# A change to a kernel

A Trainium2 kernel in raw Bass. Each change is traced through the code before it is run; then its result is given, and at the end why.

## The inputs

From the reference program:

~~~python
D_MODEL = 1024
BATCH = 1
SEQ = 2048
DEPTH = 1
DEC_BATCH = 8
DEC_SEQ = 4
PAST_LEN = 16384
PAGE_SIZE = 128
W_A = D_MODEL // 2
HGRN_EXPAND = 128
H_A = W_A // HGRN_EXPAND
DK = HGRN_EXPAND
DV = W_A // H_A
CHUNK = 32
W_B = D_MODEL // 2
POOL_WINDOWS = (2, 4, 8, 16)
N_POOL_GROUPS = len(POOL_WINDOWS)
G_B = W_B // N_POOL_GROUPS
POOL_BUF = max(POOL_WINDOWS) - 1
D_IN = 4 * W_A + 2 * W_B + 2 * D_MODEL
EPS = 1e-6
kernel_name = 'hgrn2_pool_gated_hybrid_step'
_drawn_inputs = setup_inputs
def setup_inputs(seed: int = 0) -> dict:
    key = jax.random.key(seed)
    ks = jax.random.split(key, 14)
    nrm = lambda k, s: jax.random.normal(k, s, jnp.float32)
    return {
        'x_prompt': nrm(ks[0], (BATCH, SEQ, D_MODEL)),
        'x_sample': nrm(ks[1], (DEC_BATCH, DEC_SEQ, D_MODEL)),
        'state_hgrn': 0.5 * nrm(ks[2], (DEPTH, DEC_BATCH, H_A, DK, DV)),
        'state_pool': nrm(ks[3], (DEPTH, DEC_BATCH, POOL_BUF, W_B)),
        'norm_g': 1.0 + 0.02 * nrm(ks[4], (DEPTH, D_MODEL)),
        'w_in': nrm(ks[5], (DEPTH, D_MODEL, D_IN)) * D_MODEL ** -0.5,
        'lb_logits': 0.1 * nrm(ks[6], (DEPTH + 1, W_A)),
        'hgrn_norm_g': 1.0 + 0.02 * nrm(ks[7], (DEPTH, DV)),
        'w_proj_a': nrm(ks[8], (DEPTH, W_A, D_MODEL)) * W_A ** -0.5,
        'w_pool': nrm(ks[9], (DEPTH, N_POOL_GROUPS, G_B, G_B)) * G_B ** -0.5,
        'pool_scale': 1.0 + 0.1 * nrm(ks[10], (DEPTH, W_B)),
        'w_proj_b': nrm(ks[11], (DEPTH, W_B, D_MODEL)) * W_B ** -0.5,
        'w_out': nrm(ks[12], (DEPTH, D_MODEL, D_MODEL)) * D_MODEL ** -0.5,
        'final_norm_g': 1.0 + 0.02 * nrm(ks[13], (D_MODEL,)),
    }
def setup_inputs(seed=0):
    import zlib
    import numpy as np
    out = dict(_drawn_inputs(seed))
    spreads = {}
    factors = {}
    for name, (base, spread) in spreads.items():
        noise = np.random.default_rng([zlib.crc32(name.encode()), seed]).standard_normal(out[name].shape)
        drawn = base * np.exp(spread * noise) if base else spread * noise
        out[name] = __import__('jax').numpy.asarray(drawn.astype(out[name].dtype))
    for name, factor in factors.items():
        out[name] = (out[name] * factor).astype(out[name].dtype)
    return out
~~~

## The kernel

This version passes the check below. Parts that the changes do not touch are left out, as marked.

~~~python
from contextlib import ExitStack
import numpy as np
import concourse.bass as bass
from concourse import mybir
F32 = mybir.dt.float32
F32R = mybir.dt.float32r
U32 = mybir.dt.uint32
ALU = mybir.AluOpType
ACT = mybir.ActivationFunctionType
P = 128
D = 1024
KD = D // P
SEQ = 2048
NB, NT = 8, 4
SAMPLE = NB * NT
T = 416
TILES = (SEQ + SAMPLE) // T
H = 4
G = 4
CHUNK = 32
NG = 3
PT = T - SAMPLE
BUF = 15
WINDOWS = (2, 4, 8, 16)
EPS = 1e-6
QSCALE = float(P) ** -0.5
RAW = 2
RING = 4
AHEAD = RING - 1
EARLY = 4
FIRST = EARLY + 2
UNITS = [(kind, h) for h in range(H) for kind in "fqig"]
# ... lines 33 to 38 left out
NU = len(UNITS)
SLOT = {u: s for s, u in enumerate(UNITS)}
ACCS = []
for _kind, _i in UNITS:
    ACCS += [("ya", _i), ("yb", _i)] if _kind == "y" else [(_kind, _i)]
NA = len(ACCS)
ACC = {a: n for n, a in enumerate(ACCS)}
NZ = 4
LAST_ACC = [ACC[("yb", i)] if kind == "y" else ACC[(kind, i)] for kind, i in UNITS]
MIX_SLOT = {22: 0, 23: 1, 25: 2, 26: 3}
MEANS_SPLIT = {19 + 2 * g: g for g in range(G)}
XSQ_SLOT = {28 + 2 * k: k for k in range(KD)}
XNORM = 46
H_SLOT = {47 + k: k for k in range(KD)}
SCALED = [(kind, i) for kind, i in UNITS if kind in ("f", "q", "g", "b", "ma", "mb")]
# ... lines 54 to 63 left out
        B4_USES.append(("xssq", 0))
B5_USES.append(("yssq", 0))
C_NG, C_GN, C_PS, C_FG, C_LB = 0, 8, 9, 13, 21
C_N = 29
Y_ORDER = [k for _, k in sorted([(4 * h + 13, h) for h in range(H)]
                                + [(s + 0.5, 4 + g) for s, g in MIX_SLOT.items()])]
MASKS = 26
ZEROED = 9
LN_EXP = "natural_log_exp_and_others"
LB_STEPS = 8
KJ = 4
DQ, DG, DR0, DR1, DK, C_FAC = 0, 4, 5, 8, 10, 14
POOL_OUT = 3
RC_FIRST = G + 1
YNORM = 4
def step_kernel(nc, xT, w_all, consts, w_pool, s_in, buf_in, yT, sp_out, pp_out, ss_out, ps_out):
    with ExitStack() as ctx:
        start = (int(nc.sbuf_base) + 63) // 64 * 64
        top = [start]
        def put(name, shape, dt=F32, at=None, parts=P):
            size = 4 * int(np.prod(shape))
            if at is None:
                at = top[0]
                top[0] += (size + 31) // 32 * 32
            return nc.alloc_sbuf_tensor_at(name, [parts, *shape], dt, offset=at)
        def region(size):
            at = top[0]
            top[0] += (size + 31) // 32 * 32
            return at
        B = 4 * T
        BS = (B + 255) // 256 * 256
        def begin_at(offset):
            top[0] += (offset - top[0]) % 256
# ... lines 97 to 104 left out
        def pad(name, shape):
            assert 4 * int(np.prod(shape)) <= BS - B
            return put(name, shape, F32, pads.pop())
# ... lines 108 to 144 left out
        ysq = [put(f"ysq{i}", [T], F32, r3 + i * B) for i in range(2)]
        yacc = put("yacc", [T], F32, r3 + 6 * B)
        yrs = put("yrs", [T], F32, r3 + 8 * B)
# ... lines 148 to 152 left out
        sqh = put("sqh", [T], F32R, sqh_at)
        sql = {n: put(f"sql_{n}", [T], F32R, at) for n, at in (("head", hg[names.index("osq")]), ("x", xacc_at),
                                                               ("y", r3 + 6 * B))}
        xrs = xsq[0]
        xr_at = region(KD * B)
        xres = put("xres", [KD, T], F32, xr_at)
# ... lines 159 to 181 left out
        EXT = BUF + T
# ... lines 183 to 190 left out
        cst = pad("cst", [C_N])
# ... lines 192 to 197 left out
        ones_r = put("ones_r", [P], F32R)
        ident = put("ident", [P])
        lb = pad("lb", [8, H])
        eps_t = pad("eps_t", [1])
# ... lines 202 to 205 left out
        Z = [ctx.enter_context(nc.psum_tensor(f"Z{i}", [P, 512], F32)) for i in range(NZ)]
        B4, B5, B6, B7 = [ctx.enter_context(nc.psum_tensor(f"B{i}", [P, 512], F32)) for i in range(4, 8)]
        def sem(name):
            return ctx.enter_context(nc.semaphore(name))
# ... lines 210 to 216 left out
        acc_done, tv_done, tk_done, sc_done = sem("acc_done"), sem("tv_done"), sem("tk_done"), sem("sc_done")
        p_done, o_done, ssq_done, mix_done = sem("p_done"), sem("o_done"), sem("ssq_done"), sem("mix_done")
        xssq_done, yssq_done = sem("xssq_done"), sem("yssq_done")
        whi_made, sq_made, sg_made, sb_made = sem("whi_made"), sem("sq_made"), sem("sg_made"), sem("sb_made")
        logf_made, exp_made, osq_made, rst_made = sem("logf_made"), sem("exp_made"), sem("osq_made"), sem("rst_made")
        xsq_made, xrs_made, hhi_made = sem("xsq_made"), sem("xrs_made"), sem("hhi_made")
        yhi_made, mhi_made, ysq_made, yrs_made = sem("yhi_made"), sem("mhi_made"), sem("ysq_made"), sem("yrs_made")
        lbe_made = sem("lbe_made")
        wlo_made, kin_made, b_made, d_made = sem("wlo_made"), sem("kin_made"), sem("b_made"), sem("d_made")
        q_made, s_made, s0_copied, og_made = sem("q_made"), sem("s_made"), sem("s0_copied"), sem("og_made")
        t1_made, ylo_made, rc_used, pooled_made = sem("t1_made"), sem("ylo_made"), sem("rc_used"), sem("pooled_made")
        hist_kept, ybm_made, mlo_made = sem("hist_kept"), sem("ybm_made"), sem("mlo_made")
        h32_made, hlo_made, y_made, vms_made = sem("h32_made"), sem("hlo_made"), sem("y_made"), sem("vms_made")
        lb_made, zeroed, ptmp_made = sem("lb_made"), sem("zeroed"), sem("ptmp_made")
        wph_made, wplo_made, pmh_made, pml_made = sem("wph_made"), sem("wplo_made"), sem("pmh_made"), sem("pml_made")
        x0_summed, gained, scaled = sem("x0_summed"), sem("gained"), sem("scaled")
        kj_made, dq_made, ktm_made, vtm_made = sem("kj_made"), sem("dq_made"), sem("ktm_made"), sem("vtm_made")
        ssplit, xsplit, ysplit = sem("ssplit"), sem("xsplit"), sem("ysplit")
        ssplit_hi, xsplit_hi, ysplit_hi = sem("ssplit_hi"), sem("xsplit_hi"), sem("ysplit_hi")
        k_made, win_made, merged = sem("k_made"), sem("win_made"), sem("merged")
        xacc_made, yacc_made, masks = sem("xacc_made"), sem("yacc_made"), sem("masks")
        y_made_pool = sem("y_made_pool")
        z_read = [sem(f"z_read{i}") for i in range(NZ)]
        b4_read, b5_read = sem("b4_read"), sem("b5_read")
        def first(t):
            return isinstance(t, int) and t == 0
        def rows(g, j):
            r = 3 - j if g == 1 else j
            return slice(r * CHUNK, (r + 1) * CHUNK)
        def nth(t, per, i):
            return t * per + (i + 1)
        def acc_ready(t, kind, i):
            return nth(t, NA, ACC[(kind, i)])
        def z_bank(kind, i):
            return Z[ACC[(kind, i)] % NZ]
        def z_sem(kind, i):
            return z_read[ACC[(kind, i)] % NZ]
        def z_done(t, kind, i):
            return nth(t, NA // NZ, ACC[(kind, i)] // NZ)
        def b4_done(t, use, h):
            return nth(t, len(B4_USES), B4_USES.index((use, h))) + 1
        def b5_done(t, use, h):
            return nth(t, len(B5_USES), B5_USES.index((use, h)))
        def raw(t, n):
            return wraw0[n - RAW] if first(t) and RAW <= n < EARLY else wraw[n % RAW]
        def raw_landed(engine, t, n):
            if first(t) and n < RAW:
                engine.wait_ge(w_landed[n], 16)
            elif first(t) and n < EARLY:
                engine.wait_ge(w0_landed[n - RAW], 16)
            else:
                engine.wait_ge(w_landed[n % RAW], 16 * (t * (NU // RAW) + n // RAW))
        def s_value(t, last, h, i):
            return t * 4 * H + h * (NG + NB if last else 4) + i + 1
        def p_value(t, last, h, i):
            return t * H + h * (3 if last else 1) + i + 1
        def win_value(t, last, g, level, sample=False):
            before = sum(range(1, g + 1)) * (2 if last else 1)
            return t * 10 + before + (2 * level + sample if last else level) + 1
        def pooled_value(t, last, g):
            return t * G + g + 1
        block = ctx.enter_context(nc.Block())
        @block.sync
        def _(sp):
            for i in range(4):
                sp.dma_start(xin[:, 2 * i:2 * i + 2, :], xT[0, :, 2 * i:2 * i + 2, :]).then_inc(x0_landed[i], 16)
                if i == 0:
                    sp.dma_start(cst[:], consts).then_inc(cst_landed, 16)
                if i < RAW:
                    sp.dma_start(wraw[i][:], w_all[i]).then_inc(w_landed[i], 16)
# ... lines 287 to 292 left out
            def tile(t, last):
                for s in range(NU):
# ... lines 295 to 317 left out
                            sp.dma_start(s0[h][:], s_in[h + 2]).then_inc(s0_landed[h], 16)
                    if s == 32:
                        if last:
                            sp.wait_ge(snew_stored, 16 * H)
                        else:
                            sp.wait_ge(y_stored, t * 16)
                        sp.dma_start(xres[:], xT[t]).then_inc(xres_landed, 16)
                if last:
                    sp.dma_start(sp_out, carry[:]).then_inc(ends_stored, 16)
                    sp.wait_ge(ybm_made, nth(t, G, G - 1))
                    sp.dma_start(pp_out, ext[:, :, PT:PT + BUF]).then_inc(ends_stored, 16)
                    sp.dma_start(ps_out, exts[:, :, :, NT:NT + BUF]).then_inc(ends_stored, 16)
                    parts = [(POOL_OUT, POOL_OUT + 2), (0, 2), (POOL_OUT + 2, KD - 1), (KD - 1, KD), (2, POOL_OUT)]
                    for lo, hi in parts:
                        if hi <= POOL_OUT:
                            sp.wait_ge(y_made_pool, hi)
                        else:
                            sp.wait_ge(y_made, t * KD + hi - POOL_OUT)
                        sp.dma_start(yT[t, :, lo:hi, :], xres[:, lo:hi, :]).then_inc(y_stored, 16)
                    sp.wait_ge(ends_stored, 48)
                    sp.wait_ge(snew_stored, 16 * H)
                    sp.wait_ge(y_stored, 16 * (TILES - 1 + len(parts)))
            def y_store(t):
                sp.wait_ge(y_made, nth(t, KD, KD - 1))
                sp.dma_start(yT[t], xres[:]).then_inc(y_stored, 16)
            tile(0, False)
            with sp.Fori(1, TILES - 1) as t:
                tile(t, False)
            tile(TILES - 1, True)
        @block.tensor
        def _(pe):
            def three(out, parts, k_rhs, first, final):
                (wh, wl), (xh, xl) = parts, k_rhs
                pe.matmul(out, wh, xh, start=first, stop=False)
                pe.matmul(out, wh, xl, start=False, stop=False)
                return pe.matmul(out, wl, xh, start=False, stop=final)
            def small(t, last, s):
                for h in range(H):
                    base = 4 * h
                    if s == base + 12:
                        pe.wait_ge(ssplit, nth(t, H, h))
                        pe.wait_ge(b4_read, b4_done(t, "ssq", h) - 1)
                        sum_squares(B4, "head").then_inc(ssq_done, 1)
                    if s == base + 6:
                        pe.wait_ge(z_sem("i", h), z_done(t, "i", h))
                        if not h:
                            pe.wait_ge(ybm_made, t * G)
                        elif last:
                            pe.wait_ge(s_made, s_value(t, last, h - 1, NG + NB - 1))
# ... lines 367 to 369 left out
                    if s == base + 7:
                        pe.wait_ge(kj_made, nth(t, KJ * H, KJ * h + KJ - 1))
                        if not h:
                            pe.wait_ge(ybm_made, t * G)
                        elif last:
                            pe.wait_ge(s_made, s_value(t, last, h - 1, NG + 3))
# ... lines 376 to 391 left out
                        pe.matmul(B4[0:SAMPLE, PT:T], e2[:, PT:T], e1[:, PT:T], start=True,
                                  stop=True).then_inc(sc_done, 1)
                    if s == base + 8:
                        pe.wait_ge(ktm_made, nth(t, H, h))
# ... lines 396 to 398 left out
                        if not last:
                            mm = pe.matmul(B6[:, 3 * P:4 * P], ktm[:, 3, :], vtm[:, 3, :], start=True, stop=True)
                        mm.then_inc(p_done, 1)
                        if last:
                            pe.wait_ge(vms_made, 2 * h + 1)
# ... lines 404 to 410 left out
                if s in MIX_SLOT:
# ... lines 412 to 418 left out
                    else:
                        pe.wait_ge(ybm_made, nth(t, G, g - 2))
                    three((B6, B7)[g % 2][:, 0:T], (wph[:, g, :], wplo[:, g, :]),
                          (pooled_hi[g % 2][:], pooled_lo[g % 2][:]), True, True).then_inc(mix_done, 1)
                if s == XNORM and not last:
                    pe.wait_ge(b4_read, b4_done(t, "xssq", 0) - 1)
                    pe.wait_ge(xsplit, t + 1)
                    sum_squares(B4, "x").then_inc(xssq_done, 1)
                if s == YNORM and not first(t):
                    y_squares(t - 1, False)
            def transposes(bank, src, done, rest):
                for g in range(NG):
                    pe.transpose(bank[:, g * P:(g + 1) * P], src[:, g * P:(g + 1) * P], ident[:])
                pe.transpose(bank[0:SAMPLE, 3 * P:4 * P], rest[:, PT:T], ident[:]).then_inc(done, 1)
            def sample_products(bank, v):
                pe.matmul(bank[:], ktm[:, 3, :], v[:], start=True, stop=True).then_inc(p_done, 1)
            def y_squares(t, last):
                pe.wait_ge(ysplit, t + 1)
                pe.wait_ge(b5_read, b5_done(t, "yssq", 0) - 1)
                mm = sum_squares(B5, "y", not last)
                if last:
                    pe.wait_ge(ysq_made, nth(t, KD, KD - 1))
                    mm = pe.matmul(B5[:, 0:T], ones_r[:].bitcast(F32), ysq[(KD - 1) % 2][:], start=False, stop=True)
                mm.then_inc(yssq_done, 1)
            def sum_squares(bank, what, final=True):
                pe.matmul(bank[:, 0:T], ones_r[:], sqh[:], start=True, stop=False)
                return pe.matmul(bank[:, 0:T], ones_r[:], sql[what][:], start=False, stop=final)
            def outputs(t, last, h):
                pe.wait_ge(b4_read, b4_done(t, "scores", h))
                pe.wait_ge(b5_read, b5_done(t, "o", h) - 1)
                for g in range(3):
                    c = slice(g * P, (g + 1) * P)
                    pe.matmul(B5[:, c], vtm[:, g, :], at_sb[:, c], start=(g == 0), stop=False,
                              skip_group_check=True)
                a3 = ats[:] if last else at_sb[:, PT:T]
                pe.matmul(B5[:, PT:T], vtm[:, 3, :], a3, start=False, stop=False,
# ... lines 455 to 465 left out
                if last:
                    pe.wait_ge(s0_landed[h % 2], 16 * (h // 2 + 1))
                    for b in range(NB):
                        c = PT + b * NT
                        mm = pe.matmul(B5[:, c:c + NT], s0[h % 2][:, b, :], q2[h % 2][:, c:c + NT],
                                       start=False, stop=(b == NB - 1), skip_group_check=True)
                mm.then_inc(o_done, 1)
            def product(t, s, acc, blocks):
                opened(t, acc)
                out = Z[ACC[acc] % NZ][:, 0:T]
                for i, (k, hi, lo, ready, value) in enumerate(blocks):
                    if ready is not None:
                        pe.wait_ge(ready, value)
                    mm = part(s, out, k, hi, lo, i == 0, i == len(blocks) - 1)
                mm.then_inc(acc_done, 1)
            def opened(t, acc):
                n = ACC[acc]
                pe.wait_ge(z_read[n % NZ], t * (NA // NZ) + n // NZ)
            def part(s, out, k, hi, lo, first, final):
                c = slice(k * P, (k + 1) * P)
                return three(out, (whi[s % RING][:, c], wlo[s % RING][:, c]), (hi[:], lo[:]), first, final)
# ... lines 487 to 496 left out
                        def ready(k):
                            return (ylo_made, nth(t, 8, Y_ORDER.index(k))) if i == 0 else (None, None)
# ... lines 499 to 521 left out
            def first_unit():
                out = Z[0][:, 0:T]
                pe.wait_ge(whi_made, 1)
                for k in range(KD):
                    c = slice(k * P, (k + 1) * P)
                    pe.wait_ge(hhi_made, k + 1)
                    pe.matmul(out, whi[0][:, c], hhi[k][:], start=(k == 0), stop=False)
                    pe.wait_ge(hlo_made, k + 1)
                    pe.matmul(out, whi[0][:, c], hlo[k][:], start=False, stop=False)
                    if k:
                        first_low(out, k - 1, False)
                first_low(out, KD - 1, True).then_inc(acc_done, 1)
            def first_low(out, k, final):
                if k == 0:
                    pe.wait_ge(wlo_made, 1)
                return pe.matmul(out, wlo[0][:, k * P:(k + 1) * P], hhi[k][:], start=False, stop=final)
            def x_squares():
                for i in range(2):
                    pe.wait_ge(x0_summed, KD - 3 + i)
                    mm = pe.matmul(B4[:, 0:T], ones_r[:].bitcast(F32), h0[i][:], start=(i == 0), stop=(i == 1))
                mm.then_inc(xssq_done, 1)
# ... lines 543 to 549 left out
        def _(act):
            def split(t, n):
                raw_landed(act, t, n)
                act.activation(whi[n % RING][:], raw(t, n)[:], ACT.Copy).then_inc(whi_made, 1)
            def x_square(t, k):
                if k == 0:
                    act.wait_ge(xin_landed, 16 * t + 16)
                if k >= 3:
                    act.wait_ge(xacc_made, nth(t, KD - 1, k - 3))
                act.activation(xacc[:] if k == 0 else xsq[k % 2][:], xin[:, k, :],
                               ACT.Square).then_inc(xsq_made, 1)
            def x_norm(value, out):
                act.wait_ge(xssq_done, value)
                act.activation(out[:], B4[:, 0:T], ACT.Ln, bias=eps_t[:], scale=1.0 / D).then_inc(b4_read, 1)
            def x_norm_exp(value, b4_value, out):
                act.wait_ge(b4_read, b4_value)
                act.activation(out[:], out[:], ACT.Exp, scale=-0.5).then_inc(xrs_made, 1)
            def h_hi(value, k):
                act.wait_ge(h32_made, (value - 2) * KD + k + 1)
                act.activation(hhi[k][:], h32[k % 2][:], ACT.Copy).then_inc(hhi_made, 1)
            def sigmoid(t, kind, i, out, done):
                if first(t):
                    act.wait_ge(scaled, SCALED.index((kind, i)) + 1)
                else:
                    act.wait_ge(acc_done, acc_ready(t, kind, i))
                act.activation(out[:], z_bank(kind, i)[:, 0:T], ACT.Sigmoid).then_inc(done, 1)
            def decays(t, last, h):
                act.wait_ge(z_sem("f", h), z_done(t, "f", h))
                act.activation(logf[:], sf[h % 2][:], ACT.Ln, bias=lb0[:, h:h + 1],
                               scale=oml[:, h:h + 1]).then_inc(logf_made, 1)
                act.wait_ge(b_made, nth(t, H, h))
                act.activation(e3[h % 2][:], bc[:], ACT.Exp).then_inc(exp_made, 1)
                act.wait_ge(d_made, nth(t, 2 * H, 2 * h))
                act.activation(e1[:], dd[:], ACT.Exp).then_inc(exp_made, 1)
                act.activation(e2[:], dd[:], ACT.Exp, scale=-1.0).then_inc(exp_made, 1)
                act.wait_ge(d_made, nth(t, 2 * H, 2 * h + 1))
                act.activation(e4[:], dl[:], ACT.Exp).then_inc(exp_made, 1)
            def head_norm(t, h):
                act.wait_ge(ssq_done, nth(t, H, h))
                act.activation(rst[:], B4[:, 0:T], ACT.Ln, bias=eps_t[:], scale=1.0 / P).then_inc(b4_read, 1)
                act.wait_ge(b4_read, b4_done(t, "ssq", h))
                act.activation(rst[:], rst[:], ACT.Exp, scale=-0.5).then_inc(rst_made, 1)
            def tile(t, last):
                for s in range(NU):
# ... lines 594 to 598 left out
                    for h in range(H):
# ... lines 600 to 617 left out
                        if s == 4 * h + 9:
                            act.wait_ge(o_done, nth(t, H, h))
                            act.activation(osq[:], B5[:, 0:T], ACT.Square).then_inc(osq_made, 1)
                            act.activation(o_sb[:], B5[:, 0:T], ACT.Copy).then_inc(b5_read, 1)
                        if s == 4 * h + 13:
                            act.wait_ge(og_made, nth(t, H, h))
# ... lines 624 to 632 left out
                    for g in range(G):
                        if s == 17 + 2 * g and not first(t):
                            act.wait_ge(acc_done, acc_ready(t, "u", g))
                            act.wait_ge(hist_kept, t * G)
                            z = z_bank("u", g)
# ... lines 638 to 661 left out
                    if s in MIX_SLOT:
                        g = MIX_SLOT[s]
                        act.wait_ge(ybm_made, nth(t, G, g))
                        act.activation(yhi[4 + g][:], bg[g % 3][:], ACT.Copy).then_inc(yhi_made, 1)
                    kind, j = UNITS[s - 1] if s else (None, 0)
# ... lines 667 to 672 left out
                    if s == XNORM and not last:
                        act.preload_act_table_set(LN_EXP)
                        x_norm(t + 2, xrs)
                        x_norm_exp(t + 2, b4_done(t, "xssq", 0), xrs)
                    if kind == "y":
                        act.wait_ge(merged, nth(t, KD, j))
                        act.activation(mhi[j][:], mA[j % 2][:], ACT.Copy).then_inc(mhi_made, 1)
                    if s in H_SLOT and not last:
                        h_hi(t + 2, H_SLOT[s])
                    if kind == "out":
                        y_square(t, j)
                if last:
                    y_square(t, KD - 1)
                    act.preload_act_table_set(LN_EXP)
                    y_norm(t)
            def y_norm(t):
                act.wait_ge(yssq_done, t + 1)
                act.activation(yrs[:], B5[:, 0:T], ACT.Ln, bias=eps_t[:], scale=1.0 / D).then_inc(b5_read, 1)
                act.wait_ge(b5_read, b5_done(t, "yssq", 0))
                act.activation(yrs[:], yrs[:], ACT.Exp, scale=-0.5).then_inc(yrs_made, 1)
            def y_square(t, j):
                act.wait_ge(z_sem("out", j), z_done(t, "out", j))
                if j >= 3:
                    act.wait_ge(yacc_made, nth(t, KD - 1, j - 3))
                act.activation(yacc[:] if j == 0 else ysq[j % 2][:], xres[:, j, :], ACT.Square).then_inc(ysq_made, 1)
            act.preload_act_table_set(LN_EXP)
            act.wait_ge(zeroed, ZEROED)
            act.wait_ge(cst_landed, 16)
            def weighted_hi(k):
                act.wait_ge(x0_landed[k // 2], 16)
                act.activation(hhi[k][:], xin[:, k, :], ACT.Copy,
                               scale=cst[:, C_NG + k:C_NG + k + 1]).then_inc(hhi_made, 1)
            def square(k):
                act.activation(h0[k][:], xin[:, k, :], ACT.Square).then_inc(xsq_made, 1)
            weighted_hi(0)
            weighted_hi(1)
# ... lines 709 to 719 left out
            act.wait_ge(lb_made, 3)
            act.activation(lb[:, 3:5], lb[:, 3:5], ACT.Exp).then_inc(lbe_made, 1)
            for n in range(3, FIRST):
                if n >= RING:
                    act.wait_ge(acc_done, n - RING + 1)
                split(0, n)
            x_norm(1, xrs0)
# ... lines 727 to 733 left out
        def _(dve):
            def split(t, n):
                dve.wait_ge(whi_made, nth(t, NU, n))
                dve.tensor_tensor(wlo[n % RING][:], raw(t, n)[:], whi[n % RING][:].bitcast(F32),
                                  ALU.subtract).then_inc(wlo_made, 1)
            def h_block(value, k):
                if k == 0:
                    dve.wait_ge(xrs_made, value)
                if 2 <= k < KD:
                    dve.wait_ge(hlo_made, (value - 1) * KD + k - 1)
                if k < KD:
                    dve.scalar_tensor_tensor(out=h32[k % 2][:], in0=xin[:, k, :],
                                             scalar=cst[:, C_NG + k:C_NG + k + 1], in1=xrs[:], op0=ALU.mult,
                                             op1=ALU.mult).then_inc(h32_made, 1)
                if k:
                    dve.wait_ge(hhi_made, (value - 1) * KD + k)
                    dve.tensor_tensor(hlo[k - 1][:], h32[(k - 1) % 2][:], hhi[k - 1][:].bitcast(F32),
                                      ALU.subtract).then_inc(hlo_made, 1)
            def gated(t, kind, i, out, made, scalar):
                dve.wait_ge(made, nth(t, 4, i))
                dve.scalar_tensor_tensor(out=out[:], in0=z_bank(kind, i)[:, 0:T], scalar=scalar, in1=out[:],
                                         op0=ALU.mult, op1=ALU.mult).then_inc(z_sem(kind, i), 1)
# ... lines 756 to 789 left out
            def chunk_decay(h):
                return e3[h % 2][:, 0:PT].rearrange("p (g j n) -> p g j n", g=NG, n=CHUNK)[:, :, :, CHUNK - 1]
            def scores(t, last, h):
                dve.wait_ge(sc_done, nth(t, H, h))
                dve.wait_ge(o_done, t * H + h)
                if h == 0:
                    dve.wait_ge(s_made, t * H * 4)
                dve.tensor_copy(s_all[:, 0, :], carry[:, h, :]).then_inc(s0_copied, 1)
                dve.copy_predicated(at_sb[:, 0:PT], cmask[:].bitcast(U32).rearrange("p a b -> p (a b)"),
                                    B4[:, 0:PT])
                out3, mask3 = (ats[0:SAMPLE, :], cmask_s[0:SAMPLE]) if last else (
                    at_sb[0:SAMPLE, PT:T], cmask[0:SAMPLE, 0:1, 0:SAMPLE])
                dve.copy_predicated(out3, mask3.bitcast(U32).rearrange("p a b -> p (a b)"),
                                    B4[0:SAMPLE, PT:T]).then_inc(b4_read, 1)
            def decayed_keys(t, h):
                dve.wait_ge(k_made, nth(t, 2 * H, 2 * h + 1))
                k2 = e4[:, 0:PT].rearrange("p (g j n) -> p g j n", g=NG, n=CHUNK)
                q = q2[h % 2][:, 0:PT].rearrange("p (g j n) -> p g j n", g=NG, n=CHUNK)
                def decayed(out, src, factors):
                    dve.tensor_tensor(out, src, factors.unsqueeze(len(src.shape) - 1).broadcast_to(list(src.shape)),
                                      ALU.mult).then_inc(kj_made, 1)
                decayed(qr0[:], q[:, :, 1:4, :], dec[:, :, DR0:DR0 + 3])
                decayed(qr1[:], q[:, :, 2:4, :], dec[:, :, DR1:DR1 + 2])
                end = dec[:, :, DK + 3:DK - 1:-1]
                decayed(kj4[:, 0:NG:2], k2[:, 0:NG:2], end[:, 0:NG:2])
                decayed(kj4[:, 1, ::-1], k2[:, 1], end[:, 1])
            def update(t, last, h, g):
                if g == 0:
                    dve.wait_ge(p_done, p_value(t, last, h, 0))
                else:
                    dve.wait_ge(s_made, s_value(t, last, h, g - 1))
                s_in = s_all[:, g, :] if g else carry[:, h, :]
                s_out = carry[:, h, :] if g == (NG - 1 if last else NG) else s_all[:, g + 1, :]
                decay = dec[:, g, DG:DG + 1] if g < NG else e3[h % 2][:, T - 1:T]
                dve.scalar_tensor_tensor(out=s_out, in0=s_in, scalar=decay, in1=B6[:, g * P:(g + 1) * P],
                                         op0=ALU.mult, op1=ALU.add).then_inc(s_made, 1)
            def updates(t, last, h):
                for g in range(NG if last else NG + 1):
                    update(t, last, h, g)
                if last:
                    for b in range(4):
                        sample_update(t, h, b)
            def sample_update(t, h, b):
                if b % 4 == 0:
                    dve.wait_ge(p_done, p_value(t, True, h, 1 + b // 4))
                if b == 0:
                    dve.wait_ge(s0_landed[h % 2], 16 * (h // 2 + 1))
                    if h:
                        dve.wait_ge(snew_stored, 16 * h)
                e = PT + b * NT + NT - 1
                dve.scalar_tensor_tensor(out=snew[min(h, 1)][:, b, :], in0=s0[h % 2][:, b, :], scalar=e3[h % 2][:, e:e + 1],
                                         in1=(B7, B6)[b // 4][:, (b % 4) * P:(b % 4 + 1) * P], op0=ALU.mult,
                                         op1=ALU.add).then_inc(s_made, 1)
# ... lines 843 to 864 left out
            def merge(t, j):
                for acc, gate, out, n in (("ya", gA, mA, 0), ("yb", gB, mB, 1)):
                    dve.wait_ge(acc_done, acc_ready(t, acc, j))
                    dve.wait_ge(z_sem("m" + acc[1], j), z_done(t, "m" + acc[1], j))
                    dve.tensor_tensor(out[j % 2][:], z_bank(acc, j)[:, 0:T], gate[j % 3][:],
                                      ALU.mult).then_inc(z_sem(acc, j), 1)
            def merged_rest(t, j):
                dve.wait_ge(mhi_made, nth(t, KD, j))
                dve.tensor_tensor(mlo[j][:], mA[j % 2][:], mhi[j][:].bitcast(F32), ALU.subtract).then_inc(mlo_made, 1)
            def residual(t, j):
                if j == 0:
                    dve.wait_ge(xres_landed, 16 * t + 16)
                dve.wait_ge(acc_done, acc_ready(t, "out", j))
                dve.tensor_tensor(xres[:, j, :], z_bank("out", j)[:, 0:T], xres[:, j, :],
                                  ALU.add).then_inc(z_sem("out", j), 1)
            def tile(t, last):
                for s in range(NU):
# ... lines 882 to 911 left out
                    for h in range(H):
                        if s == 4 * h + 1:
                            dve.wait_ge(z_sem("f", h), z_done(t, "f", h))
                            dve.tensor_scalar(kin[h % 2][:], sf[h % 2][:], noml[:, h:h + 1], oml[:, h:h + 1],
                                              ALU.mult, ALU.add).then_inc(kin_made, 1)
                        if s == 4 * h + 2:
                            gated(t, "q", h, qf[h % 2], sq_made, QSCALE)
# ... lines 919 to 970 left out
                    if s in MIX_SLOT:
                        g = MIX_SLOT[s]
                        dve.wait_ge(mix_done, nth(t, G, g))
                        dve.wait_ge(z_sem("b", g), z_done(t, "b", g))
                        dve.tensor_tensor(bg[g % 3][:], (B6, B7)[g % 2][:, 0:T], bg[g % 3][:],
                                          ALU.mult).then_inc(ybm_made, 1)
                        dve.wait_ge(yhi_made, nth(t, 8, Y_ORDER.index(4 + g)))
                        dve.tensor_tensor(ylo[4 + g][:], bg[g % 3][:], yhi[4 + g][:].bitcast(F32),
                                          ALU.subtract).then_inc(ylo_made, 1)
                    if kind == "y":
                        merged_rest(t, j)
                    if kind == "out":
                        residual(t, j)
                        if last and 2 <= j < 2 + POOL_OUT:
                            dve.wait_ge(ysq_made, nth(t, KD, j - 2))
                            dve.tensor_scalar(xres[:, j - 2, :], xres[:, j - 2, :], cst[:, C_FG + j - 2:C_FG + j - 1],
                                              None, ALU.mult).then_inc(gained, 1)
                    if s in H_SLOT and not last:
                        h_block(t + 2, H_SLOT[s])
                        if H_SLOT[s] == KD - 1:
                            h_block(t + 2, KD)
                    if s == 27 and not last:
                        for g in range(G):
                            ins = dve.memset(rc[:, g, :], 1.0 / WINDOWS[g])
                        ins.then_inc(rc_used, 1)
                if last:
                    y_split(t, True)
                    residual(t, KD - 1)
                    output(t, range(POOL_OUT, KD))
            def y_split(t, last):
                dve.wait_ge(yacc_made, nth(t, KD - 1, KD - 3 if last else KD - 2))
                if last:
                    dve.wait_ge(ssq_done, nth(t, H, H - 1))
                else:
                    dve.wait_ge(xssq_done, t + 2)
                split_squares(yacc, "y", (ysplit_hi, ysplit), t + 1)
            def split_squares(src, what, made, value):
                dve.tensor_copy(sqh[:], src[:]).then_inc(made[0], 1)
                dve.wait_ge(made[0], value)
                dve.tensor_tensor(sql[what][:], src[:], sqh[:].bitcast(F32), ALU.subtract).then_inc(made[1], 1)
            def output(t, blocks):
                dve.wait_ge(yrs_made, t + 1)
                for j in blocks:
                    dve.scalar_tensor_tensor(out=xres[:, j, :], in0=xres[:, j, :],
                                             scalar=cst[:, C_FG + j:C_FG + j + 1], in1=yrs[:], op0=ALU.mult,
                                             op1=ALU.mult).then_inc(y_made, 1)
            zero = [ext[:, :, 0:BUF], carry[:], at_sb[:], ats[:], fac[:], ktm[:, 3, :], vtm[:, 3, :]]
            for z in zero:
                dve.memset(z, 0.0).then_inc(zeroed, 1)
            dve.memset(eps_t[:], EPS).then_inc(zeroed, 1)
            dve.wait_ge(masks, 1)
            dve.tensor_copy(ones_r[:], ones[:]).then_inc(zeroed, 1)
            l0, l1 = cst[:, C_LB:C_LB + H], cst[:, C_LB + H:C_LB + 2 * H]
            dve.wait_ge(cst_landed, 16)
# ... lines 1025 to 1028 left out
            def weighted_lo(k):
                dve.wait_ge(hhi_made, k + 1)
                dve.scalar_tensor_tensor(out=hlo[k][:], in0=xin[:, k, :], scalar=cst[:, C_NG + k:C_NG + k + 1],
                                         in1=hhi[k][:].bitcast(F32), op0=ALU.mult,
                                         op1=ALU.subtract).then_inc(hlo_made, 1)
            def scale(kind, i):
                if kind in ("y", "out"):
                    return
                z = z_bank(kind, i)[:, 0:T]
                dve.wait_ge(acc_done, acc_ready(0, kind, i))
                if kind == "i":
                    v, zv, r = [a.rearrange("p (g j n) -> p g j n", g=NG, n=CHUNK)
# ... lines 1041 to 1046 left out
                else:
                    dve.tensor_tensor(z, z, xrs0[:], ALU.mult).then_inc(scaled, 1)
            def bounds():
                dve.wait_ge(lbe_made, 1)
                dve.tensor_tensor(lb[:, 6], lb[:, 3], lb[:, 4], ALU.add).then_inc(lb_made, 1)
                dve.wait_ge(lb_made, 4)
                dve.reciprocal(lb[:, 7], lb[:, 6]).then_inc(lb_made, 1)
                dve.wait_ge(lb_made, 5)
                dve.tensor_tensor(lb[:, 0], lb[:, 3], lb[:, 7], ALU.mult).then_inc(lb_made, 1)
                dve.wait_ge(lb_made, 6)
                dve.tensor_scalar(lb[:, 1], lb[:, 0], -1.0, 1.0, ALU.mult, ALU.add).then_inc(lb_made, 1)
                dve.wait_ge(lb_made, 7)
                dve.tensor_scalar(lb[:, 2], lb[:, 1], -1.0, None, ALU.mult).then_inc(lb_made, 1)
            def counts():
                for g in range(G):
                    dve.tensor_scalar(rc[:, g, :], rc[:, g, :], float(WINDOWS[g]), None, ALU.min).then_inc(rc_used, 1)
                dve.wait_ge(rc_used, G)
                dve.reciprocal(rc[:], rc[:]).then_inc(rc_used, 1)
# ... lines 1065 to 1090 left out
        def _(pool):
            count = [0]
            def step(ins):
                ins.then_inc(masks, 1)
                count[0] += 1
                pool.wait_ge(masks, count[0])
            def x_sum(t, k):
                pool.wait_ge(xsq_made, (t + 1) * KD + k + 1)
                if k > 1:
                    pool.wait_ge(xacc_made, nth(t, KD - 1, k - 2))
                pool.tensor_tensor(xacc[:], xacc[:], xsq[k % 2][:], ALU.add).then_inc(xacc_made, 1)
            def y_sum(t, j):
                pool.wait_ge(ysq_made, nth(t, KD, j))
                if j > 1:
                    pool.wait_ge(yacc_made, nth(t, KD - 1, j - 2))
                pool.tensor_tensor(yacc[:], yacc[:], ysq[j % 2][:], ALU.add).then_inc(yacc_made, 1)
            def wins(level):
                return lambda lo, hi: (pa, pb)[level % 2][:, lo:hi]
            def windows(t, last, g):
# ... lines 1110 to 1114 left out
                for level in range(g + 1):
# ... lines 1116 to 1123 left out
                    else:
                        src = wins(level - 1)
                        a, b = src(first, BUF + n), src(first - w, BUF + n - w)
                    pool.tensor_tensor(wins(level)(first, BUF + n), a, b, ALU.add).then_inc(win_made, 1)
                    if last:
                        e = BUF + NT
                        if level == 0:
                            a, b = exts[:, g, :, first:e], exts[:, g, :, first - w:e - w]
                        else:
                            ss = (pas, pbs)[(level - 1) % 2]
                            a, b = ss[:, :, first:e], ss[:, :, first - w:e - w]
                        pool.tensor_tensor((pas, pbs)[level % 2][:, :, first:e], a, b, ALU.add).then_inc(win_made, 1)
            def tile(t, last):
                for s in range(NU):
# ... lines 1138 to 1146 left out
                    for g in range(G):
                        if s == 17 + 2 * g:
                            windows(t, last, g)
                    kind, j = UNITS[s - 1] if s else (None, 0)
                    if kind == "y":
                        pool.wait_ge(z_sem("yb", j), z_done(t, "yb", j))
                        pool.wait_ge(z_sem("ya", j), z_done(t, "ya", j))
                        pool.tensor_tensor(mA[j % 2][:], mA[j % 2][:], mB[j % 2][:], ALU.add).then_inc(merged, 1)
                    if s in XSQ_SLOT and not last and XSQ_SLOT[s]:
                        x_sum(t, XSQ_SLOT[s])
                    if kind == "out" and j:
                        y_sum(t, j)
                if last:
                    pool.wait_ge(gained, POOL_OUT)
                    pool.wait_ge(yrs_made, t + 1)
                    for j in range(POOL_OUT):
                        pool.tensor_tensor(xres[:, j, :], xres[:, j, :], yrs[:], ALU.mult).then_inc(y_made_pool, 1)
            for value, m in ((1.0, ones[:]), (0.0, ident[:]), (1.0, cmask[:]), (1.0, cmask_s[:]), (1.0, bmask[:]),
                             (1.0, smask[:]), (1.0, smask_s[:]), (0.0, fset[:])):
                step(pool.memset(m, value))
            step(pool.affine_select(out=ident[:], in_=ident[:], compare_op=ALU.not_equal, fill=1.0, base=0,
                                    pattern=[[-1, P]], channel_multiplier=1))
            for at in (DQ, DR0, DR1, DK):
                step(pool.memset(fset[:, :, at:at + 1], 1.0))
            step(pool.memset(smask[:].rearrange("p (c n) -> p c n", n=CHUNK)[:, :, 0:1], 0.0))
            step(pool.memset(smask_s[:].rearrange("p (c n) -> p c n", n=NT)[:, :, 0:1], 0.0))
            step(pool.affine_select(out=cmask[:], in_=cmask[:], compare_op=ALU.is_ge, fill=0.0, base=0,
                                    pattern=[[0, NG], [1, P]], channel_multiplier=-1))
            step(pool.memset(cmask[:, 1, :], 1.0))
# ... lines 1176 to 1195 left out
def column_block(w, c):
    k = w.shape[0] // P
    return w[:, c:c + P].reshape(k, P, P).transpose(1, 0, 2).reshape(P, k * P)
def kernel(x_prompt, x_sample, state_hgrn, state_pool, norm_g, w_in, lb_logits, hgrn_norm_g, w_proj_a, w_pool,
# ... lines 1200 to 1228 left out
    args = [nc.dram_tensor(n, v.shape, mybir.dt.from_np(v.dtype), kind="ExternalInput").ap()
            for n, v in arrays.items()]
    args += [nc.dram_tensor(n, v, F32, kind="ExternalOutput").ap() for n, v in outs.items()]
# ... lines 1232 to 1243 left out
~~~

## The check

Each version is built for the chip and then run in the instruction-level simulator with its race detector on. The run must end, and the outputs must be finite and agree with the reference within bounds. A version can fail by a data race, a semaphore race, a deadlock, NaN or inf, wrong values, a read of memory that it has not written, or a refusal by the build. The simulator fills memory that was never written with NaN and refuses most reads of bytes that still belong to an earlier tile. The race detector takes semaphore waits and drains, with what follows from them, as order. Queue order serves between TensorE's matmuls and transposes, except in the row-tile case below; on another engine it does not order a compute instruction's write after an earlier compute instruction's read, whatever the distance. It also counts as data races, when nothing orders them, two engines on one PSUM bank and 32-partition quadrant, reads included; two matmuls from different row tiles of one tiling mode into one bank and quadrant; and two Pool instructions in which different Q7 cores both read or both write the same 16 partitions, the cores being counted from each operand's start partition. A wait on an engine's compute instruction covers its earlier compute instructions. Most reads of SBUF or PSUM bytes last written under another tensor's name are refused, padding included.

## Change 1, to the kernel above

~~~diff
--- before.py
+++ after.py
@@ -73,7 +73,7 @@
 LB_STEPS = 8
 KJ = 4
 DQ, DG, DR0, DR1, DK, C_FAC = 0, 4, 5, 8, 10, 14
-POOL_OUT = 3
+TAIL = [slice(0, T // 2), slice(T // 2, T)]
 RC_FIRST = G + 1
 YNORM = 4
 def step_kernel(nc, xT, w_all, consts, w_pool, s_in, buf_in, yT, sp_out, pp_out, ss_out, ps_out):
@@ -229,13 +229,13 @@
         h32_made, hlo_made, y_made, vms_made = sem("h32_made"), sem("hlo_made"), sem("y_made"), sem("vms_made")
         lb_made, zeroed, ptmp_made = sem("lb_made"), sem("zeroed"), sem("ptmp_made")
         wph_made, wplo_made, pmh_made, pml_made = sem("wph_made"), sem("wplo_made"), sem("pmh_made"), sem("pml_made")
-        x0_summed, gained, scaled = sem("x0_summed"), sem("gained"), sem("scaled")
+        x0_summed, scaled, tail_read = sem("x0_summed"), sem("scaled"), sem("tail_read")
         kj_made, dq_made, ktm_made, vtm_made = sem("kj_made"), sem("dq_made"), sem("ktm_made"), sem("vtm_made")
         ssplit, xsplit, ysplit = sem("ssplit"), sem("xsplit"), sem("ysplit")
         ssplit_hi, xsplit_hi, ysplit_hi = sem("ssplit_hi"), sem("xsplit_hi"), sem("ysplit_hi")
         k_made, win_made, merged = sem("k_made"), sem("win_made"), sem("merged")
         xacc_made, yacc_made, masks = sem("xacc_made"), sem("yacc_made"), sem("masks")
-        y_made_pool = sem("y_made_pool")
+        tail_made, tail_squared, tail_summed = sem("tail_made"), sem("tail_squared"), sem("tail_summed")
         z_read = [sem(f"z_read{i}") for i in range(NZ)]
         b4_read, b5_read = sem("b4_read"), sem("b5_read")
         def first(t):
@@ -327,12 +327,9 @@
                     sp.wait_ge(ybm_made, nth(t, G, G - 1))
                     sp.dma_start(pp_out, ext[:, :, PT:PT + BUF]).then_inc(ends_stored, 16)
                     sp.dma_start(ps_out, exts[:, :, :, NT:NT + BUF]).then_inc(ends_stored, 16)
-                    parts = [(POOL_OUT, POOL_OUT + 2), (0, 2), (POOL_OUT + 2, KD - 1), (KD - 1, KD), (2, POOL_OUT)]
+                    parts = [(0, 2), (2, 4), (4, 6), (6, 7), (7, KD)]
                     for lo, hi in parts:
-                        if hi <= POOL_OUT:
-                            sp.wait_ge(y_made_pool, hi)
-                        else:
-                            sp.wait_ge(y_made, t * KD + hi - POOL_OUT)
+                        sp.wait_ge(y_made, t * KD + hi)
                         sp.dma_start(yT[t, :, lo:hi, :], xres[:, lo:hi, :]).then_inc(y_stored, 16)
                     sp.wait_ge(ends_stored, 48)
                     sp.wait_ge(snew_stored, 16 * H)
@@ -435,11 +432,17 @@
             def y_squares(t, last):
                 pe.wait_ge(ysplit, t + 1)
                 pe.wait_ge(b5_read, b5_done(t, "yssq", 0) - 1)
-                mm = sum_squares(B5, "y", not last)
-                if last:
-                    pe.wait_ge(ysq_made, nth(t, KD, KD - 1))
-                    mm = pe.matmul(B5[:, 0:T], ones_r[:].bitcast(F32), ysq[(KD - 1) % 2][:], start=False, stop=True)
-                mm.then_inc(yssq_done, 1)
+                if not last:
+                    sum_squares(B5, "y").then_inc(yssq_done, 1)
+                else:
+                    pe.wait_ge(ybm_made, nth(t, G, G - 1))
+                    for bank, c in zip((B5, B6), TAIL):
+                        pe.matmul(bank[:, c], ones_r[:], sqh[:, c], start=True, stop=False)
+                        pe.matmul(bank[:, c], ones_r[:], sql["y"][:, c], start=False, stop=False)
+                    for i, (bank, c) in enumerate(zip((B5, B6), TAIL)):
+                        pe.wait_ge(tail_squared, i + 1)
+                        pe.matmul(bank[:, c], ones_r[:].bitcast(F32), ysq[(KD - 1) % 2][:, c], start=False,
+                                  stop=True).then_inc(tail_summed, 1)
             def sum_squares(bank, what, final=True):
                 pe.matmul(bank[:, 0:T], ones_r[:], sqh[:], start=True, stop=False)
                 return pe.matmul(bank[:, 0:T], ones_r[:], sql[what][:], start=False, stop=final)
@@ -682,9 +685,19 @@
                     if kind == "out":
                         y_square(t, j)
                 if last:
-                    y_square(t, KD - 1)
                     act.preload_act_table_set(LN_EXP)
-                    y_norm(t)
+                    for i, c in enumerate(TAIL):
+                        act.wait_ge(tail_made, i + 1)
+                        if i == 0:
+                            act.wait_ge(yacc_made, nth(t, KD - 1, KD - 4))
+                        act.activation(ysq[(KD - 1) % 2][:, c], xres[:, KD - 1, c], ACT.Square).then_inc(tail_squared, 1)
+                    for i, (bank, c) in enumerate(zip((B5, B6), TAIL)):
+                        act.wait_ge(tail_summed, i + 1)
+                        act.activation(yrs[:, c], bank[:, c], ACT.Ln, bias=eps_t[:], scale=1.0 / D).then_inc(tail_read, 1)
+                    for i, c in enumerate(TAIL):
+                        act.wait_ge(tail_read, i + 1)
+                        ins = act.activation(yrs[:, c], yrs[:, c], ACT.Exp, scale=-0.5)
+                    ins.then_inc(yrs_made, 1)
             def y_norm(t):
                 act.wait_ge(yssq_done, t + 1)
                 act.activation(yrs[:], B5[:, 0:T], ACT.Ln, bias=eps_t[:], scale=1.0 / D).then_inc(b5_read, 1)
@@ -981,10 +994,6 @@
                         merged_rest(t, j)
                     if kind == "out":
                         residual(t, j)
-                        if last and 2 <= j < 2 + POOL_OUT:
-                            dve.wait_ge(ysq_made, nth(t, KD, j - 2))
-                            dve.tensor_scalar(xres[:, j - 2, :], xres[:, j - 2, :], cst[:, C_FG + j - 2:C_FG + j - 1],
-                                              None, ALU.mult).then_inc(gained, 1)
                     if s in H_SLOT and not last:
                         h_block(t + 2, H_SLOT[s])
                         if H_SLOT[s] == KD - 1:
@@ -995,8 +1004,11 @@
                         ins.then_inc(rc_used, 1)
                 if last:
                     y_split(t, True)
-                    residual(t, KD - 1)
-                    output(t, range(POOL_OUT, KD))
+                    dve.wait_ge(acc_done, acc_ready(t, "out", KD - 1))
+                    for c in TAIL:
+                        dve.tensor_tensor(xres[:, KD - 1, c], z_bank("out", KD - 1)[:, c], xres[:, KD - 1, c],
+                                          ALU.add).then_inc(tail_made, 1)
+                    output(t, range(KD))
             def y_split(t, last):
                 dve.wait_ge(yacc_made, nth(t, KD - 1, KD - 3 if last else KD - 2))
                 if last:
@@ -1156,11 +1168,6 @@
                         x_sum(t, XSQ_SLOT[s])
                     if kind == "out" and j:
                         y_sum(t, j)
-                if last:
-                    pool.wait_ge(gained, POOL_OUT)
-                    pool.wait_ge(yrs_made, t + 1)
-                    for j in range(POOL_OUT):
-                        pool.tensor_tensor(xres[:, j, :], xres[:, j, :], yrs[:], ALU.mult).then_inc(y_made_pool, 1)
             for value, m in ((1.0, ones[:]), (0.0, ident[:]), (1.0, cmask[:]), (1.0, cmask_s[:]), (1.0, bmask[:]),
                              (1.0, smask[:]), (1.0, smask_s[:]), (0.0, fset[:])):
                 step(pool.memset(m, value))
~~~

### Trace

1. The diff, hunk by hunk.
 - Constants: `POOL_OUT` goes and `TAIL` comes, columns 0:208 and 208:416.
 - Semaphores: `gained` and `y_made_pool` go; `tail_read`, `tail_made`, `tail_squared`, `tail_summed` come.
 - SP: `parts` is five ascending ranges, all waiting on `y_made`.
 - TensorE `y_squares`: the last tile uses B5[:, 0:208] and B6[:, 208:416], with a new wait on `ybm_made`.
 - ScalarE end of last tile: `y_square(t, 7)` and `y_norm(t)` become halved Square, Ln and Exp on `ysq[1]` and `yrs`.
 - VectorE loop: the gain multiply for blocks 0..2 goes.
 - VectorE end: `residual(t, 7)` becomes two half adds into `xres[:, 7, c]`, then `output(t, range(KD))`.
 - Pool: the final multiplies by `yrs` go.

2. Names and semaphore budget. Every printed use of `POOL_OUT`, `gained` and `y_made_pool` lies in a removed line. Net semaphores are plus two. The printed declarations number under a hundred, and the Trainium skill gives 256 per core. No SBUF or PSUM tensor is added.

3. Orphaned waits. The old tail incremented `z_sem("out", 7)`, `ysq_made` for block 7, `yssq_done` and `b5_read`; the new one increments none of them. Who waits on these final values?
 - `z_sem("out", 7)` was awaited by `y_square(t, 7)`, removed for the last tile. The loop reaches only j=6, since `kind, j = UNITS[s - 1]` and s ends at NU-1.
 - `ysq_made` at `nth(t, KD, KD - 1)` was awaited by the removed TensorE line. Pool's `y_sum` in the last tile also stops at j=6, needing t*8+7, which `y_square(t, 6)` provides.
 - `yssq_done` at t+1 was awaited by `y_norm(t)`, no longer called at the end. The definition remains for earlier tiles.
 - `b5_read` for the last "yssq" was awaited by the old Exp, which now uses `tail_read`.
 No wait is left without its increment.

4. VectorE half adds. `dve.wait_ge(acc_done, acc_ready(t, "out", KD - 1))` precedes both, so the Z bank is complete before it is read. The arrival of `xres` was awaited in `residual` at j=0. Each add has one PSUM input and one SBUF input, writes fp32 to SBUF, and increments `tail_made` to 1 and 2. Each half works in place on identical bytes.

5. ScalarE Squares. Half 0 waits `tail_made` 1 and reads columns 0:208, while VectorE may still be writing 208:416: disjoint bytes. Half 1 waits 2. Is `ysq[1]` free? It last held block 5, read by `y_sum(t, 5)`, which increments `yacc_made` to t*7+5. The wait is `nth(t, 7, 4)` = t*7+5: exact. It stands before half 0 and therefore also before half 1. That Pool sum waited for block 5's Square, so the two ScalarE writes are ordered too. Square after `preload_act_table_set(LN_EXP)` has a printed precedent: the start-up loads the same set and defines `square(k)` with `ACT.Square`.

6. What the sum contains. `y_split(t, True)` waits `nth(t, 7, 5)` = t*7+6, which is `y_sum(t, 6)`. So `yacc` holds blocks 0..6, and `sqh` plus `sql["y"]` represent it. The third matmul adds block 7. Each half adds all three terms over the same columns. The sum is complete and nothing is counted twice.

7. TensorE, B5. `b5_read` at `b5_done(t, "yssq", 0) - 1` still guards the previous reader. ScalarE's Square of B5 comes before its Copy, so the Copy's increment covers both. The group opens with `start=True` on B5[:, 0:208], then two matmuls with start false hit the same columns, the last with `stop=True`. The zero region is B5's bank, and the B6 group opened in between is in another bank, so neither clears the other's bits. Columns 208:416 of B5 are not read afterwards.

8. TensorE, B6: is someone still reading it? In the printed lines B6 carries state products, sample products 4..7, then mix results for even g. The last printed use is g=2 at slot 25, read by the `bg` multiply, which increments `ybm_made`. The new wait is `nth(t, 4, 3)` = t*4+4, after g=3, and so covers g=2 and earlier VectorE instructions. The last writer before that is TensorE itself, in queue order with full row tiles. Part of the mix's guard on older B6 readers is left out, but the `ysplit` wait also covers every earlier VectorE read. The new matmuls add no reader before the `Ln`. No bank race follows.

9. Dtypes and reads. `ones_r`, `sqh` and `sql["y"]` are F32R over 208 columns, and the last matmul bitcasts `ones_r` to F32 beside F32 `ysq`, as the removed line did. `ysq[1][:, c]` was written under the same name by the matching Square, guaranteed by `tail_squared` i+1. Output sizes are 832 bytes, below one 2 KiB bank.

10. Could the cross-engine chain cycle? VectorE adds need `acc_done` for out 7; Squares need the adds; TensorE needs Squares; Ln needs TensorE. The call site of `y_squares(t, True)` is left out. The old version already waited there for block 7's Square, which depends on the same `acc_done`, so an order that admitted the old wait admits this one. TensorE opens both groups before waiting on `tail_squared`, and nothing in the Square path waits on TensorE after out 7. No cycle.

11. Ln and Exp on `yrs`. Ln half 0 waits `tail_summed` 1 and reads B5 while TensorE may be writing B6: different banks. Ln half 1 waits 2. Is `yrs` still being read by the previous tile's `output`? That ran on VectorE before `y_split(t, True)`; TensorE waited on `ysplit` before the sums, so `tail_summed` carries that order. Aliased users of the r3 region on ScalarE are covered by `tail_squared` inside the same chain, and Pool's through `yacc_made`. Exp half i waits `tail_read` i+1 before reading in place. That covers same-engine read-after-write, which queue order alone would not.

12. Semaphore races. Each new semaphore has one incrementing engine and two increments in its in-order queue, and each wait at 1 or 2 identifies one of them. ScalarE and VectorE queues are strict FIFO, and matmuls complete in program order by the Trainium skill. `yrs_made` rises once, on the second Exp, to t+1; a wait there covers the first Exp.

13. `output(t, range(KD))`. It waits `yrs_made` t+1. Behind that stand both half adds and both Squares through the tail chain, and `y_square` for blocks 0..6 as earlier ScalarE instructions. So overwriting `xres` follows every read. The gain is now applied exactly once to blocks 0..2, because the earlier gain multiply was removed together with Pool's multiply.

14. Stores. After earlier tiles `y_made` is t*8, as `y_store` waits t*8+8 for a full tile. The last tile adds 8 in order 0..7. The waits t*8 + 2, 4, 6, 7, 8 match blocks done. The parts cover 0..8 without gap or overlap. Five stores still meet `16 * (TILES - 1 + len(parts))`.

15. Weighing. No fault was found. The riskiest new access is the write of B6[:, 208:416], a bank the old tail did not use; `pe.wait_ge(ybm_made, nth(t, G, G - 1))` closes it. Remaining doubt lies in left-out uses of the removed names and in the hidden call site. The forecast is a pass.

Verdict before the run: it passes the check (chance of passing: 90 in 100).

### Result

The version passed the check. It also gave the right result on a Trainium2 chip.

## Why change 1 passed

A near version failed with a data race:

~~~text
PsumBankConflict: PSUM bank conflict (core 0): Activation READ(B5) and the earlier PE WRITE(B5) both use PSUM bank 5, partitions 0-31, and nothing orders them: the earlier instruction is PE instruction #7714 and engine Activation is only synchronized with PE instructions through #7713.
Prior Instruction I-6361 :  PE Matmult wait:S[tail_squared]>=2 out=[dt.float32@B5_set+208:[[512, 128], [1, 208]]] in=[dt.float32@ysq1_163_set+208:[[416, 128], [1, 208]], dt.float32@ones_r_214_set:[[128, 128], [1, 128]]] start_tensor_calc=False stop_tensor_calc=True tile_size=(128, 128) tile_position=(0, 0)  update:S[tail_summed]++1
[cut]
~~~

From that version to this one:

~~~diff
--- before.py
+++ after.py
@@ -433,12 +433,15 @@
                 pe.wait_ge(ysplit, t + 1)
                 pe.wait_ge(b5_read, b5_done(t, "yssq", 0) - 1)
-                mm = sum_squares(B5, "y", not last)
                 if not last:
-                    mm.then_inc(yssq_done, 1)
+                    sum_squares(B5, "y").then_inc(yssq_done, 1)
                 else:
-                    for i, c in enumerate(TAIL):
+                    pe.wait_ge(ybm_made, nth(t, G, G - 1))
+                    for bank, c in zip((B5, B6), TAIL):
+                        pe.matmul(bank[:, c], ones_r[:], sqh[:, c], start=True, stop=False)
+                        pe.matmul(bank[:, c], ones_r[:], sql["y"][:, c], start=False, stop=False)
+                    for i, (bank, c) in enumerate(zip((B5, B6), TAIL)):
                         pe.wait_ge(tail_squared, i + 1)
-                        pe.matmul(B5[:, c], ones_r[:].bitcast(F32), ysq[(KD - 1) % 2][:, c], start=False, stop=True,
-                                  skip_group_check=True).then_inc(tail_summed, 1)
+                        pe.matmul(bank[:, c], ones_r[:].bitcast(F32), ysq[(KD - 1) % 2][:, c], start=False,
+                                  stop=True).then_inc(tail_summed, 1)
             def sum_squares(bank, what, final=True):
                 pe.matmul(bank[:, 0:T], ones_r[:], sqh[:], start=True, stop=False)
@@ -689,7 +692,7 @@
                             act.wait_ge(yacc_made, nth(t, KD - 1, KD - 4))
                         act.activation(ysq[(KD - 1) % 2][:, c], xres[:, KD - 1, c], ACT.Square).then_inc(tail_squared, 1)
-                    for i, c in enumerate(TAIL):
+                    for i, (bank, c) in enumerate(zip((B5, B6), TAIL)):
                         act.wait_ge(tail_summed, i + 1)
-                        act.activation(yrs[:, c], B5[:, c], ACT.Ln, bias=eps_t[:], scale=1.0 / D).then_inc(tail_read, 1)
+                        act.activation(yrs[:, c], bank[:, c], ACT.Ln, bias=eps_t[:], scale=1.0 / D).then_inc(tail_read, 1)
                     for i, c in enumerate(TAIL):
                         act.wait_ge(tail_read, i + 1)
~~~

The most fragile place is the first `Ln`. It waits only `act.wait_ge(tail_summed, i + 1)` with i = 0, so TensorE may still be writing the second half. This version pairs the halves as `zip((B5, B6), TAIL)` in both engines: `Ln` reads B5 columns 0:208 while the later matmul writes B6 columns 208:416.

The near version kept both halves in B5. Its message gives an Activation READ(B5) against PE #7714, a matmul into `B5_set+208` that waits `tail_squared` at 2, with Activation synchronized only through #7713. The reader's own line is cut, but it is likely the half-0 `Ln`. Disjoint columns did not help, because the rule goes by PSUM bank and 32-partition quadrant. The message, the stated check and the Trainium skill's PSUM page agree on that, and the page adds that such overlap raises an error on the chip. The near version on a chip: not run.

Moving half 1 to B6 needs that bank free. Its last printed reader is the `bg` multiply for g = 2. `pe.wait_ge(ybm_made, nth(t, G, G - 1))` covers it, and so does the `ysplit` wait, since `y_split` follows it on VectorE. All matmuls of one half stay in one bank, each opened once with `start=True`, so each sum is complete.

The trace in hindsight. The forecast was right. Step 11 decided it: "reads B5 while TensorE may be writing B6: different banks" is exactly the overlap on which the near version failed. Step 15 ranked the B6 write as riskiest instead, an access that two waits cover. Recounted: `nth(t, KD - 1, KD - 4)` is t*7+5, `y_split` waits t*7+6, the `ybm_made` wait is t*4+4, and the stores wait t*8 plus 2, 4, 6, 7, 8. Steps 8 and 10 touch left-out lines, namely older B6 guards and the call site of `y_squares`. Step 11 speaks of aliased users of the r3 region, whose layout is partly left out, so that remark is a guess. The pass settles these doubts for the check, and the chip run gave right values.

To carry over. When a PSUM result is cut into column halves so that ScalarE reads one while TensorE finishes the other, check that the halves lie in different banks, because disjoint columns of one bank and quadrant still conflict. Then check that the newly used bank's last reader is awaited.
